# Expert value tiles streamed two per DMA, with the expert-index split reworked to match the new row layout

A Trainium2 kernel in raw Bass, reviewed for correctness before it was run.

## The reference

~~~python
import math
import jax, jax.numpy as jnp
from jax import lax
import numpy as np
D_MODEL = 1024
BATCH = 1
SEQ = 1024
DEPTH = 1
MEM_LEN = 256
LN_EPS = 1e-5
DN_ALPHA = (2.0 * DEPTH) ** 0.25
DN_BETA = (8.0 * DEPTH) ** -0.25
DIL_GROUPS = ((128, 1), (512, 4), (2048, 16))
N_DIL_GROUPS = 3
DIL_HEADS = 4
DIL_HEAD_DIM = 128
DIL_WIDTH = DIL_HEADS * DIL_HEAD_DIM
DIL_GROUP_COLS = N_DIL_GROUPS * DIL_HEADS * DIL_HEAD_DIM
DIL_QKV_COLS = 3 * DIL_GROUP_COLS
DIL_BLOCK = 128
REL_BUCKETS = 32
REL_MAX_DIST = 2048
HG_HEADS = 4
HG_DK = 128
HG_DV = 128
HG_WIDTH = HG_HEADS * HG_DV
HG_COLS = 4 * HG_WIDTH
HG_I_OFF = DIL_QKV_COLS + HG_WIDTH
HG_CHUNK = 64
MEM_HEADS = 4
MEM_HEAD_DIM = 128
MEM_WIDTH = MEM_HEADS * MEM_HEAD_DIM
N_BRANCHES = 3
GATE_COLS = N_BRANCHES * D_MODEL
IN_COLS = DIL_QKV_COLS + HG_COLS + MEM_WIDTH + GATE_COLS
IN_SPLITS = (DIL_QKV_COLS, DIL_QKV_COLS + HG_COLS, DIL_QKV_COLS + HG_COLS + MEM_WIDTH)
PEER_HEADS = 8
PEER_N_KEYS = 128
PEER_N_EXPERTS = PEER_N_KEYS * PEER_N_KEYS
PEER_DHALF = 128
PEER_DKEY = 2 * PEER_DHALF
PEER_TOPK = 16
PEER_TOK_BLOCK = 128
kernel_name = 'hybrid_dilated_hgrn2_mem_peer_deepnorm'
def _layer_norm(t, g, b):
    t32 = t.astype(jnp.float32)
    mu = jnp.mean(t32, axis=-1, keepdims=True)
    var = jnp.mean(jnp.square(t32 - mu), axis=-1, keepdims=True)
    return ((t32 - mu) * lax.rsqrt(var + LN_EPS) * g.astype(jnp.float32) + b.astype(jnp.float32)).astype(t.dtype)
def _t5_bucket(dist):
    max_exact = REL_BUCKETS // 2
    n = np.maximum(dist, 0)
    large = max_exact + (np.log(np.maximum(n, 1) / max_exact) / math.log(REL_MAX_DIST / max_exact)
                         * (REL_BUCKETS - max_exact)).astype(np.int32)
    large = np.minimum(large, REL_BUCKETS - 1)
    return np.where(n < max_exact, n, large).astype(np.int32)
def _dilated_group(q, k, v, bias_table, window, dilation):
    b, s, h, hd = q.shape
    span = dilation * DIL_BLOCK
    sp = -(-s // span) * span
    sub = sp // dilation
    nb = sub // DIL_BLOCK
    def to_blocks(t):
        t = jnp.pad(t, ((0, 0), (0, sp - s), (0, 0), (0, 0)))
        t = t.reshape(b, sub, dilation, h, hd).transpose(0, 2, 1, 3, 4)
        return t.reshape(b, dilation, nb, DIL_BLOCK, h, hd)
    def with_prev(t):
        prev = jnp.pad(t[:, :, :-1], ((0, 0), (0, 0), (1, 0), (0, 0), (0, 0), (0, 0)))
        return jnp.concatenate([prev, t], axis=3)
    qb = to_blocks(q)
    kb = with_prev(to_blocks(k))
    vb = with_prev(to_blocks(v))
    qi = np.arange(DIL_BLOCK)[:, None]
    kj = np.arange(2 * DIL_BLOCK)[None, :]
    delta = qi + DIL_BLOCK - kj
    in_window = (delta >= 0) & (delta <= window // dilation)
    rel = jnp.transpose(bias_table[_t5_bucket(delta * dilation)], (2, 0, 1)).astype(jnp.float32)
    not_first = np.arange(nb)[:, None, None] > 0
    valid = in_window[None] & (not_first | (kj >= DIL_BLOCK)[None])
    logits = jnp.einsum('brnqhd,brnkhd->brnhqk', qb, kb).astype(jnp.float32) * (hd ** -0.5) + rel[None, None, None]
    logits = jnp.where(valid[None, None, :, None], logits, -jnp.inf)
    lse = jax.nn.logsumexp(logits, axis=-1)
    p = jnp.exp(logits - lse[..., None])
    o = jnp.einsum('brnhqk,brnkhd->brnqhd', p.astype(v.dtype), vb)
    o = o.reshape(b, dilation, sub, h, hd).transpose(0, 2, 1, 3, 4).reshape(b, sp, h, hd)[:, :s]
    lse = lse.transpose(0, 1, 2, 4, 3).reshape(b, dilation, sub, h).transpose(0, 2, 1, 3).reshape(b, sp, h)[:, :s]
    return o, lse
def _dilated_attention(dil, rel_bias):
    b, s, _ = dil.shape
    dil = dil.reshape(b, s, 3, N_DIL_GROUPS, DIL_HEADS, DIL_HEAD_DIM)
    outs, lses = [], []
    for g_idx, (window, dilation) in enumerate(DIL_GROUPS):
        o_g, lse_g = _dilated_group(dil[:, :, 0, g_idx], dil[:, :, 1, g_idx], dil[:, :, 2, g_idx],
                                    rel_bias[:, g_idx * DIL_HEADS:(g_idx + 1) * DIL_HEADS], window, dilation)
        outs.append(o_g)
        lses.append(lse_g)
    w_groups = jax.nn.softmax(jnp.stack(lses, axis=0), axis=0)
    o = jnp.einsum('gbsh,gbshd->bshd', w_groups, jnp.stack(outs, axis=0).astype(jnp.float32))
    return o.reshape(b, s, DIL_WIDTH).astype(dil.dtype)
def _hgrn2(f_raw, i_in, q_in, g_in, lb, norm_w):
    b, s, _ = f_raw.shape
    n = s // HG_CHUNK
    def heads(t):
        return t.astype(jnp.float32).reshape(b, n, HG_CHUNK, HG_HEADS, -1).transpose(0, 3, 1, 2, 4)
    lbh = lb.astype(jnp.float32).reshape(HG_HEADS, 1, 1, HG_DK)
    f = lbh + (1.0 - lbh) * jax.nn.sigmoid(heads(f_raw))
    log_f = jnp.log(f)
    key = 1.0 - f
    qh = heads(q_in)
    ih = heads(i_in)
    a = jnp.cumsum(log_f, axis=3)
    a_mid = a[:, :, :, HG_CHUNK // 2 - 1:HG_CHUNK // 2]
    a_last = a[:, :, :, -1:]
    causal = np.tril(np.ones((HG_CHUNK, HG_CHUNK), dtype=bool))
    sc = jnp.einsum('bhncd,bhnsd->bhncs', qh * jnp.exp(a - a_mid), key * jnp.exp(a_mid - a))
    o_intra = jnp.einsum('bhncs,bhnsv->bhncv', jnp.where(causal, sc, 0.0), ih)
    upd = jnp.einsum('bhncd,bhncv->bhndv', key * jnp.exp(a_last - a), ih)
    decay = jnp.exp(a_last[:, :, :, 0])
    def step(state, inp):
        dec, u = inp
        return dec[..., None] * state + u, state
    init = jnp.zeros((b, HG_HEADS, HG_DK, HG_DV), jnp.float32)
    _, before = lax.scan(step, init, (jnp.moveaxis(decay, 2, 0), jnp.moveaxis(upd, 2, 0)))
    before = jnp.moveaxis(before, 0, 2)
    o_inter = jnp.einsum('bhncd,bhndv->bhncv', qh * jnp.exp(a), before)
    o = o_intra + o_inter
    o = o * lax.rsqrt(jnp.mean(o * o, axis=-1, keepdims=True) + LN_EPS)
    o = o.transpose(0, 2, 3, 1, 4).reshape(b, s, HG_WIDTH)
    o = o * norm_w.astype(jnp.float32) * jax.nn.silu(g_in.astype(jnp.float32))
    return o.astype(f_raw.dtype)
def _memory_attention(q_in, mem, w_mem_kv):
    b, s, _ = q_in.shape
    m = mem.shape[1]
    k, v = jnp.split(jnp.einsum('bmd,de->bme', mem, w_mem_kv), 2, axis=-1)
    q = q_in.reshape(b, s, MEM_HEADS, MEM_HEAD_DIM)
    k = k.reshape(b, m, MEM_HEADS, MEM_HEAD_DIM)
    v = v.reshape(b, m, MEM_HEADS, MEM_HEAD_DIM)
    logits = jnp.einsum('bshd,bmhd->bhsm', q, k).astype(jnp.float32) * (MEM_HEAD_DIM ** -0.5)
    p = jax.nn.softmax(logits, axis=-1)
    return jnp.einsum('bhsm,bmhd->bshd', p.astype(v.dtype), v).reshape(b, s, MEM_WIDTH)
def _peer(h, w_q, sub_keys, u_tab, v_tab):
    b, s, d = h.shape
    q = jnp.einsum('bsd,dk->bsk', h, w_q).reshape(b, s, PEER_HEADS, 2, PEER_DHALF)
    sc = jnp.einsum('bshpk,hpnk->bshpn', q, sub_keys).astype(jnp.float32)
    s1, i1 = lax.top_k(sc[..., 0, :], PEER_TOPK)
    s2, i2 = lax.top_k(sc[..., 1, :], PEER_TOPK)
    cand = (s1[..., :, None] + s2[..., None, :]).reshape(b, s, PEER_HEADS, PEER_TOPK * PEER_TOPK)
    cidx = (i1[..., :, None] * PEER_N_KEYS + i2[..., None, :]).reshape(b, s, PEER_HEADS, PEER_TOPK * PEER_TOPK)
    top, pos = lax.top_k(cand, PEER_TOPK)
    idx = jnp.take_along_axis(cidx, pos, axis=-1)
    gate = jax.nn.softmax(top, axis=-1)
    n_blk = (b * s) // PEER_TOK_BLOCK
    xb = h.reshape(n_blk, PEER_TOK_BLOCK, d)
    ib = idx.reshape(n_blk, PEER_TOK_BLOCK, PEER_HEADS * PEER_TOPK)
    gb = gate.reshape(n_blk, PEER_TOK_BLOCK, PEER_HEADS * PEER_TOPK).astype(h.dtype)
    def block(args):
        xt, it, gt = args
        act = jax.nn.gelu(jnp.einsum('td,ted->te', xt, u_tab[it]), approximate=False)
        return jnp.einsum('te,ted->td', gt * act, v_tab[it])
    return lax.map(block, (xb, ib, gb)).reshape(b, s, d)
def setup_inputs(seed: int = 0) -> dict:
    key = jax.random.key(seed)
    ks = jax.random.split(key, 18)
    f32 = jnp.float32
    def nrm(k, shape, scale):
        return jax.random.normal(k, shape, f32) * scale
    col_scale = np.ones((IN_COLS,), np.float32)
    col_scale[2 * DIL_GROUP_COLS:3 * DIL_GROUP_COLS] = DN_BETA
    col_scale[HG_I_OFF:HG_I_OFF + HG_WIDTH] = DN_BETA
    mem_scale = np.concatenate([np.ones((MEM_WIDTH,)), np.full((MEM_WIDTH,), DN_BETA)]).astype(np.float32)
    d_inv = D_MODEL ** -0.5
    return {
        'x': nrm(ks[0], (BATCH, SEQ, D_MODEL), 1.0),
        'mem': nrm(ks[1], (BATCH, MEM_LEN, D_MODEL), 1.0),
        'w_in': nrm(ks[2], (DEPTH, D_MODEL, IN_COLS), d_inv) * jnp.asarray(col_scale),
        'b_gate': nrm(ks[3], (DEPTH, GATE_COLS), 0.1),
        'w_mem_kv': nrm(ks[4], (DEPTH, D_MODEL, 2 * MEM_WIDTH), d_inv) * jnp.asarray(mem_scale),
        'rel_bias': nrm(ks[5], (REL_BUCKETS, N_DIL_GROUPS * DIL_HEADS), 0.3),
        'hgrn_lb': nrm(ks[6], (DEPTH + 1, HG_HEADS * HG_DK), 0.1),
        'hgrn_norm_w': 1.0 + nrm(ks[7], (DEPTH, HG_WIDTH), 0.05),
        'w_branch': nrm(ks[8], (DEPTH, N_BRANCHES, DIL_WIDTH, D_MODEL), DIL_WIDTH ** -0.5 * DN_BETA),
        'w_out': nrm(ks[9], (DEPTH, D_MODEL, D_MODEL), d_inv * DN_BETA),
        'ln1_g': 1.0 + nrm(ks[10], (DEPTH, D_MODEL), 0.05),
        'ln1_b': nrm(ks[11], (DEPTH, D_MODEL), 0.02),
        'w_peer_q': nrm(ks[12], (DEPTH, D_MODEL, PEER_HEADS * PEER_DKEY), d_inv),
        'peer_sub_keys': nrm(ks[13], (DEPTH, PEER_HEADS, 2, PEER_N_KEYS, PEER_DHALF), PEER_DHALF ** -0.5),
        'peer_u': nrm(ks[14], (DEPTH, PEER_N_EXPERTS, D_MODEL), d_inv),
        'peer_v': nrm(ks[15], (DEPTH, PEER_N_EXPERTS, D_MODEL), DN_BETA),
        'ln2_g': 1.0 + nrm(ks[16], (DEPTH, D_MODEL), 0.05),
        'ln2_b': nrm(ks[17], (DEPTH, D_MODEL), 0.02),
    }
def reference(x, mem, w_in, b_gate, w_mem_kv, rel_bias, hgrn_lb, hgrn_norm_w, w_branch, w_out,
              ln1_g, ln1_b, w_peer_q, peer_sub_keys, peer_u, peer_v, ln2_g, ln2_b):
    lb_layers = jnp.cumsum(jax.nn.softmax(hgrn_lb.astype(jnp.float32), axis=0), axis=0)
    h = x
    for layer in range(DEPTH):
        b, s, _ = h.shape
        proj = jnp.einsum('bsd,de->bse', h, w_in[layer])
        dil, hg, mem_q, gate_logits = jnp.split(proj, IN_SPLITS, axis=-1)
        a_out = _dilated_attention(dil, rel_bias)
        f_raw, i_in, q_in, g_in = jnp.split(hg, 4, axis=-1)
        b_out = _hgrn2(f_raw, i_in, q_in, g_in, lb_layers[layer], hgrn_norm_w[layer])
        c_out = _memory_attention(mem_q, mem, w_mem_kv[layer])
        branches = jnp.stack([a_out, b_out, c_out], axis=2)
        gates = jax.nn.sigmoid((gate_logits + b_gate[layer]).reshape(b, s, N_BRANCHES, D_MODEL))
        widened = jnp.einsum('bsgw,gwd->bsgd', branches, w_branch[layer])
        merged = jnp.sum(gates * widened, axis=2)
        mix = jnp.einsum('bsd,de->bse', merged, w_out[layer])
        h = _layer_norm(DN_ALPHA * h + mix, ln1_g[layer], ln1_b[layer])
        ffn = _peer(h, w_peer_q[layer], peer_sub_keys[layer], peer_u[layer], peer_v[layer])
        h = _layer_norm(DN_ALPHA * h + ffn, ln2_g[layer], ln2_b[layer])
    return h
_drawn_inputs = setup_inputs
def setup_inputs(seed=0):
    import zlib
    import numpy as np
    out = dict(_drawn_inputs(seed))
    spreads = {}
    factors = {'b_gate': 3.343, 'rel_bias': 3.58, 'hgrn_norm_w': 3.003, 'ln2_b': 2.881}
    for name, (base, spread) in spreads.items():
        noise = np.random.default_rng([zlib.crc32(name.encode()), seed]).standard_normal(out[name].shape)
        drawn = base * np.exp(spread * noise) if base else spread * noise
        out[name] = __import__('jax').numpy.asarray(drawn.astype(out[name].dtype))
    for name, factor in factors.items():
        out[name] = (out[name] * factor).astype(out[name].dtype)
    return out
~~~

## The kernel before

This version passed the check below.

Parts that the change does not touch are left out, as marked.

~~~python
import math
from contextlib import ExitStack
import numpy as np
import concourse.bass as bass
from concourse import mybir
F32 = mybir.dt.float32
F32R = mybir.dt.float32r
U32 = mybir.dt.uint32
ALU = mybir.AluOpType
ACT = mybir.ActivationFunctionType
AX = mybir.AxisListType.X
P = 128
S = 1024
D = 1024
KD = D // P
HALF = 512
NHALF = S // HALF
NB = HALF // P
NH = 4
G = 3
DIL = (1, 4, 16)
MEM = 256
CH = 64
NCH = HALF // CH
PH = 8
TOPK = 16
SLOTS = PH * TOPK
ALPHA = 2.0 ** 0.25
EPS = 1e-5
SCALE = 128.0 ** -0.5
NEG = -1e30
LOW = -3e38
BUCKETS = 32
BUCKET_MAX_DIST = 2048
NBLK = NHALF * NB
U_ROWS = 8
V_TILES = 4
TOK = 4
NTILE = P // 2
NSUB = P // TOK
HALF_T = NTILE // 2
ROWS = 2 * P
DOT_TILES = HALF_T - 4
TURN_TILE = HALF_T - 2
PICK_TILE = HALF_T // 2
E_ROWS = 4
E_GROUPS = SLOTS // E_ROWS
E_MID, E_OUT, E_PQ = 8, 8, 8
G_OUT = E_MID * (D // P) // E_ROWS
G_PQ = G_OUT + E_OUT * (D // P // 2) // E_ROWS
C_Q, C_K, C_V = 0, G * NH * P, 2 * G * NH * P
C_HG = 3 * G * NH * P
C_MQ = C_HG + 4 * NH * P
C_GATE = C_MQ + NH * P
HEAD_TILES = [("f", C_HG), ("i", C_HG + 512), ("hq", C_HG + 1024), ("g", C_HG + 1536), ("mq", C_MQ)]
for _g in range(G):
    HEAD_TILES += [(f"k{_g}", C_K + 512 * _g), (f"v{_g}", C_V + 512 * _g), (f"q{_g}", C_Q + 512 * _g)]
NT_HEAD = len(HEAD_TILES)
NT_MID = 6
T_MID = NH * NT_HEAD
T_OUT = T_MID + KD * NT_MID
T_PQ = T_OUT + KD
NT = T_PQ + 2 * PH
LATER = NT // 2 - T_MID // 2
# ... lines 65 to 77 left out
def shape_constants():
    onehot, mask = bucket_constants()
    s, c = np.arange(P)[:, None], np.arange(P)[None, :]
    causal = ((s <= c) & (s // CH == c // CH)).astype(np.uint32)
    resets = (np.arange(HALF) % CH != 0).astype(np.float32)
    return {
# ... lines 84 to 86 left out
        "c_causal": np.tile(causal, (1, NB)),
        "c_resets": np.tile(resets, (P, 1)),
        "c_mean": np.full((P, P), 1.0 / P, np.float32),
        "c_iota": np.tile(np.arange(TOPK, dtype=np.float32), (P, 1)),
        "c_keys": np.tile(np.arange(P + NTILE, dtype=np.float32) % P, (P, 1)),
# ... lines 92 to 117 left out
PE_HEAD = """P:f P:i P:hq P:g P:mq Ti P:k0 P:v0 sc P:q0 Tkl Tv0 u0 u1 P:k1 qk0a qk0b qma qmb P:v1 ho
P:q1 Tv1 p0p p0c lb0 P:k2 pmp pmc pvm qk1a qk1b P:v2 pv0 ms P:q2 Tv2 qk2a qk2b
p1p p1c lb1 pv1 p2p p2c lb2 pv2""".split()
JOBS = [n for n in PE_HEAD if ":" not in n]
DVE_HEAD = """fa key gm scan d1 inat qe ke d2 kl scm qa vt0 s0 s1 s2 s3 s4 s5 s6 s7 s8
# ... lines 123 to 125 left out
ACT_HEAD = """f i hq sg mq ln e1 e1n k0 e2 e3 kln q0 vn0 k1 x0_0 x0_1 x0_2 x0_3 ln0 xm_0 xm_1 xm_2 xm_3
pn0 sq q1 pnm vn1 vmh c0p lbc0 k2 cmp ovm x1_0 x1_1 x1_2 x1_3 ln1 ov0 pn1 rs rx q2 vn2 c1p lbc1
x2_0 x2_1 x2_2 x2_3 ln2 pn2 ov1 c2p lbc2 ov2 me er1 er2""".split()
TILE_EVAC = {"f": ("A", "f"), "i": ("A", "i"), "hq": ("A", "hq"), "g": ("V", "gm"), "mq": ("A", "mq")}
for _g in range(G):
    TILE_EVAC |= {f"k{_g}": ("A", f"k{_g}"), f"v{_g}": ("V", f"vt{_g}"), f"q{_g}": ("A", f"q{_g}")}
JOB_EVAC = {
# ... lines 133 to 141 left out
def layer(nc, A):
# ... lines 143 to 148 left out
    u_tab = A["peer_u"].rearrange("l e d -> (l e) d")
    v_tab = A["peer_v"].rearrange("l e d -> (l e) d")
    def dram(name, shape, dt=F32):
        return nc.dram_tensor(name, shape, dt, kind="Internal").ap()
# ... lines 153 to 165 left out
    with ctx:
        def sem(name):
            return ctx.enter_context(nc.semaphore(name))
        base = (nc.sbuf_base + 31) // 32 * 32
        top = [base, base]
        where = {}
        def at(name, shape, dt=F32, offset=None):
            size = (int(np.prod(shape[1:])) * 4 + 31) // 32 * 32
            if offset is None:
                offset = top[0]
            top[0] = offset + size
# ... lines 177 to 251 left out
        bmv = at("bmv", [P, NB, 4])
        def topk_tiles(tag, offset, rest=None):
            t = Tiles()
            t.skt = at("skt" + tag, [P, 2 * PH, P], offset=offset)
# ... lines 256 to 266 left out
            t.pos = at("pos" + tag, [P, PH, TOPK], U32)
            if rest is not None:
                assert top[0] <= rest + 2 * D * 4
                top[0] = follow
# ... lines 271 to 293 left out
        u_ring = at("u_ring", [P, U_ROWS, D])
        v_ring = at("v_ring", [P, V_TILES, D])
        h1 = at("h1", [P, D])
        res2 = at("res2", [P, D])
        g2 = at("g2", [P, D])
        b2 = at("b2", [P, D])
        pidx = [at(f"pidx{i}", [P, SLOTS], U32) for i in range(2)]
        pgate = [at(f"pgate{i}", [P, SLOTS]) for i in range(2)]
        by_slot = at("by_slot", [P, 3, P])
# ... lines 303 to 306 left out
        assert top[0] <= where["coefe"]
        key_u = at("key_u", [P, 2, SLOTS], U32, offset=where["hot2_0"])
        key_f = at("key_f", [P, 2, SLOTS], offset=where["hot2_1"])
        coef = coefe
        tk_tiles.append(topk_tiles("_own", where["table"] + 3 * HALF_T * P * 4, where["g2"]))
        assert top[0] <= where["table"] + 4 * HALF_T * P * 4
        ps = [ctx.enter_context(nc.psum_tensor(f"ps{i}", [P, HALF], F32)) for i in range(6)]
        h1_up = ctx.enter_context(nc.psum_tensor("h1_up", [P, 2, HALF], F32))
        ps += [h1_up[:, c, :] for c in range(2)]
        PJ = [0, 1, 6]
# ... lines 317 to 332 left out
        PE = Steps(sem("pe_head"), PE_HEAD)
        V = Steps(sem("dve_head"), DVE_HEAD)
        AC = Steps(sem("act_head"), ACT_HEAD)
        BY = {"A": AC, "V": V}
        edge_in = [sem(f"edge_in{g}") for g in range(G)]
        spilled = [sem(f"spilled{g}") for g in range(G)]
        MP = Steps(sem("mid_pe"), "G0 B0 G1 B1 G2 B2".split())
        MA = Steps(sem("mid_act"), "s0 s1 s2".split())
        MV = Steps(sem("mid_dve"), "g0 g1 a1 g2 a2 hi lo".split())
        OP = Steps(sem("out_pe"), "O0 O1 T0 T1".split())
        OA = Steps(sem("out_act"), "c0 c1".split())
        OV = Steps(sem("out_dve"), "r0 r1".split())
        res_in = sem("res_in")
        LV = Steps(sem("ln_dve"), [f"st{tb}" for tb in range(NB)] + [f"ag{tb}" for tb in range(NB)] + ["ep", "rc"]
                   + [f"{n}{tb}" for n in ("nm", "sg", "sb") for tb in range(NB)])
        LA = Steps(sem("ln_act"), ["sq"])
        h1_out = sem("h1_out")
        XP = Steps(sem("xt_pe"), [f"t{k}" for k in range(KD)])
        XA = Steps(sem("xt_act"), [f"hi{k}" for k in range(KD)])
        XV = Steps(sem("xt_dve"), [f"lo{k}" for k in range(KD)])
        QP = Steps(sem("pq_pe"), "Q0 Q1".split())
        QA = Steps(sem("pq_act"), "c0 c1".split())
        TP = Steps(sem("topk_pe"), [f"s{q}" for q in range(4)])
        TA = Steps(sem("topk_act"), ["ex"])
        TK = Steps(sem("topk_dve"), [f"{n}{q}" for q in range(4) for n in
                   "max at rest max2 at2 indf cand cmax cat crest cmax2 cat2 pos1_ pos2_ posf eq in got idx gsub".split()]
                   + "gsum grec gate".split())
        qs_in = [sem(f"qs_in{i}") for i in range(2)]
        qp_out = [sem(f"qp_out{i}") for i in range(2)]
        o_split = sem("o_split")
        tk_in, tk_out = sem("tk_in"), sem("tk_out")
        e_blk = sem("e_blk")
        e_in = [sem(f"e_in{s}") for s in range(E_ROWS)]
        e_idx, e_moved = sem("e_idx"), sem("e_moved")
        e_dots = sem("e_dots")
        e_raised = sem("e_raised")
        e_gelu = sem("e_gelu")
        zero_set = sem("zero_set")
        par_in = sem("par_in")
        pk_in = [sem(f"pk_in{i}") for i in range(2)]
        h1_in, h1_raised = sem("h1_in"), sem("h1_raised")
        res2_in = sem("res2_in")
        u_in = [sem(f"u_in{i}") for i in range(U_ROWS)]
        v_in = [sem(f"v_in{i}") for i in range(V_TILES)]
        v_used = sem("v_used")
        u_dots, u_gelu, u_coef = sem("u_dots"), sem("u_gelu"), sem("u_coef")
        key_split, key_ready = sem("key_split"), sem("key_ready")
        hot_one, hot_ready, hot_scaled = sem("hot_one"), sem("hot_ready"), sem("hot_scaled")
        turned, paired, build_out = sem("turned"), sem("paired"), sem("build_out")
        closed, summed = sem("closed"), sem("summed")
        FA = Steps(sem("fin_act"), ["sq"], seed=0)
        FV = Steps(sem("fin_dve"), "st ag ep rc nm sg sb".split(), seed=0)
        p_out = sem("p_out")
        block = ctx.enter_context(nc.Block())
        def psum_by_residue(t, dil):
            return t.rearrange("p (j r) -> p r j", r=dil)
        def grouped(t, dil):
            return t.rearrange("p (r j) -> p r j", r=dil)
        def apart(eng):
            eng.sem_inc(waited, 1)
        def dots_before(n, k):
            return SLOTS * (n - 1) + k
        def turn_item(n):
            return (NSUB + 1) * n
        def pair_item(n, sub):
            return (NSUB + 1) * n + 1 + sub
        def build_bank(item):
            return ps[4 + item % 2]
        def first_row(n):
            return HALF_T * ((7 + 5 * n) % 8)
        def row_of(n, i1):
            return (first_row(n) + (i1 + NTILE * (n % 2)) % P) % ROWS
        def tile_key(p, i):
            late = i // HALF_T
            return i % HALF_T + HALF_T * (((0, 3), (2, 1))[p % 2][late])
# ... lines 408 to 415 left out
        TOPK_TILE = HALF_T // 2
        def topk_at(tile):
            c = tile - TOPK_TILE
            return (c // 16, c // 4 % 4, c % 4) if 0 <= c < 16 * NB else None
        def score_bank(tb, q):
            return (2 if TOPK_TILE + 16 * tb + 4 * q < NTILE else 4) + q % 2
# ... lines 422 to 427 left out
        SETUP_DMAS = 16 * (2 + 2 * NH + 4 * NH + 3)
# ... lines 429 to 431 left out
        def _(sp):
# ... lines 433 to 581 left out
                    mid_weight(LATER, 0, t)
                with sp.Fori(1, KD) as j:
                    for t in range(NT_MID):
                        mid_weight(LATER, j, t)
                late_weights(1, LATER)
            for hf in range(NHALF):
                if hf == 0:
                    first_half()
                else:
                    second_half()
                sp.wait_ge(stage, 3 * boundary(hf, 3))
                sp.dma_start(h1_d[NB * hf:NB * hf + NB].rearrange("b p d -> p b d"), res[:, :, :]).then_inc(h1_out, 16)
                sp.wait_ge(h1_out, 16 * (hf + 1))
                if hf == 0:
                    load_x(1)
                else:
                    sp.wait_ge(stage, 3 * boundary(1, 4))
            def load_picks(n):
                sp.dma_start(pidx[n % 2][:, :], idx_d[n]).then_inc(pk_in[n % 2], 16)
                sp.dma_start(pgate[n % 2][:, :], gate_d[n]).then_inc(pk_in[n % 2], 16)
            def load_h1(n):
                sp.dma_start(h1[:, :], h1_d[n]).then_inc(h1_in, 16)
            def load_values(p, i):
                j = NTILE * p + i
                first = P * tile_key(p, i)
                sp.wait_ge(v_used, j + 1)
                sp.dma_start(v_ring[:, j % V_TILES, :], v_tab[first:first + P, :]).then_inc(v_in[j % V_TILES], 16)
            load_picks(0)
            load_picks(1)
            load_h1(1)
            load_topk(1)
            load_queries(1, 0, 0)
            load_queries(1, 0, 1)
            for p in range(NBLK + 1):
                for i in range(NTILE):
                    part = topk_at(NTILE * p + i + 3)
                    if part and part[2] == 0 and part[:2] > (0, 1):
                        load_queries(1, *part[:2])
                    if p == 0 and i == 4:
                        sp.wait_ge(turned, 1)
                        load_picks(2)
                        sp.wait_ge(h1_raised, 1)
                        load_h1(2)
                        sp.dma_start(res2[:, :], h1_d[0]).then_inc(res2_in, 16)
                    if i == PICK_TILE + HALF_T and p + 3 < NBLK:
                        sp.wait_ge(h1_raised, p + 2)
                        load_h1(p + 3)
                        if p == 1:
                            sp.wait_ge(tk_out, 32 * NB * 2 + 32)
                            sp.dma_start(g2[:, :], A["ln2_g"].to_broadcast([P, D])).then_inc(par_in, 16)
                            sp.dma_start(b2[:, :], A["ln2_b"].to_broadcast([P, D])).then_inc(par_in, 16)
                        sp.wait_ge(turned, p + 2)
                        load_picks(p + 3)
                    if i == 24 and p >= 2:
                        sp.wait_ge(FV.sem, FV.after("sb", p - 2))
                        sp.dma_start(out_d[0, P * (p - 2):P * (p - 1), :], res2[:, :]).then_inc(p_out, 16)
                    if i == 44 and p >= 2:
                        sp.wait_ge(p_out, 16 * (p - 1))
                        sp.dma_start(res2[:, :], h1_d[p - 1]).then_inc(res2_in, 16)
                    load_values(p, i)
            sp.wait_ge(FV.sem, FV.after("sb", NBLK - 1))
            sp.dma_start(out_d[0, P * (NBLK - 1):P * NBLK, :], res2[:, :]).then_inc(p_out, 16)
            sp.wait_ge(p_out, 16 * NBLK)
        @block.gpsimd
        def _(pool):
            for b in range(2):
                pool.sem_inc(w_split[b], 2)
            pool.memset(zero1[:, :], 0.0).then_inc(zero_set, 1)
            pool.wait_ge(zero_set, 1)
            def split_lo_only(b, m, k=KD):
                pool.wait_ge(w_split[b], 2 * m + 3)
                pool.tensor_tensor(out=w_lo[b][:, 0:k, :], in0=w_raw[b][:, 0:k, :], in1=w_hi[b][:, 0:k, :].bitcast(F32),
                                   op=ALU.subtract).then_inc(w_split[b], 1)
            def split_hi_lo(b, m):
                pool.wait_ge(w_landed[b], 16 * m + 16)
                pool.wait_ge(w_used[b], m + 1)
                apart(pool)
                pool.wait_ge(w_saved[b], 32 * m + 32)
                pool.tensor_tensor(out=w_hi[b][:, :, :], in0=w_raw[b][:, :, :],
                                   in1=zero1[:, :].unsqueeze(2).to_broadcast([P, KD, P]), op=ALU.add).then_inc(w_split[b], 1)
                split_lo_only(b, m)
            def u_rows(first, last, group, slot):
                for k in range(first, last):
                    s, r, g = k % E_ROWS, k // E_ROWS % 2, group + k // E_ROWS
                    pool.wait_ge(e_dots, E_ROWS * g + s + 1)
                    if s == 0:
                        pool.wait_ge(e_blk, 48)
                        pool.tensor_copy(icole[:, r, :], pidxe[:, bass.ds(slot + k, E_ROWS)]).then_inc(e_idx, 1)
                        pool.wait_ge(e_idx, g + 1)
                    apart(pool)
                    pool.indirect_dma_start(out=e_ring[:, s, :], out_offset=None, in_=u_tab,
                                            in_offset=bass.IndirectOffsetOnAxis(ap=icole[:, r, s:s + 1], axis=0)).then_inc(e_in[s], 16)
            with pool.Fori(0, NH) as h:
# ... lines 675 to 694 left out
            for n in range(1, NBLK):
                pool.wait_ge(pk_in[n % 2], 32 * (n // 2) + 32)
                for k in range(SLOTS):
                    pool.wait_ge(u_dots, dots_before(n, k) + 1)
                    pool.indirect_dma_start(
                        out=u_ring[:, k % U_ROWS, :], out_offset=None, in_=u_tab,
                        in_offset=bass.IndirectOffsetOnAxis(ap=pidx[n % 2][:, k:k + 1], axis=0)).then_inc(u_in[k % U_ROWS], 16)
        @block.tensor
        def _(pe):
# ... lines 704 to 707 left out
            for b in range(2):
                pe.sem_inc(hi_used[b], 1)
            pe.sem_inc(v_used, V_TILES)
            pe.wait_ge(const_in, 176)
            pe.transpose(ps[0][:, 0:36], rows36[:, :], ident[0:36, 0:36]).then_inc(setup_pe, 1)
# ... lines 713 to 743 left out
            def tile(n, hi, lo, k_n, out, ready=False):
# ... lines 745 to 749 left out
                for k in range(k_n):
                    first = pe.matmul(out, w_hi[b][:, k, :], hi[:, k, :], start=(k == 0), stop=False)
                    if k == 0:
                        first.then_inc(w_used[1 - b], 1)
                    pe.matmul(out, w_hi[b][:, k, :], lo[:, k, :], start=False, stop=False)
                if ready:
# ... lines 756 to 979 left out
            def turn(n):
                pe.wait_ge(key_ready, n + 1)
                pe.wait_ge(u_coef, n + 1)
                item = turn_item(n)
                if item >= 2:
                    pe.wait_ge(build_out, item - 1)
                transposes(build_bank(item), [key_f[:, 0, :], key_f[:, 1, :], coef[:, :]]).then_inc(turned, 1)
            def raise_h1(n):
                pe.wait_ge(h1_in, 16 * n)
                for c in range(2):
                    last = pe.matmul(h1_up[:, c, :], ident[:, :], h1[:, HALF * c:HALF * c + HALF], start=True, stop=True)
                last.then_inc(h1_raised, 1)
            def pair(n, sub):
                item = pair_item(n, sub)
                pe.wait_ge(hot_ready, NSUB * n + sub + 1)
                pe.wait_ge(hot_scaled, NSUB * n + sub + 1)
                if item >= 2:
                    pe.wait_ge(build_out, item - 1)
                for m in range(TOK):
                    last = pe.matmul(build_bank(item)[:, P * m:P * m + P], hot2[sub % 2][:, m, :], hot1[sub % 2][:, m, :], start=True, stop=True)
                last.then_inc(paired, 1)
            def values_of(p, i):
                j = NTILE * p + i
                i1 = tile_key(p, i)
                pe.wait_ge(v_in[j % V_TILES], 16 * (j // V_TILES) + 16)
                for n in range(max(p - 1, 0), min(p, NBLK - 1) + 1):
                    if n == p and i == 0:
                        pe.wait_ge(build_out, pair_item(p, NSUB - 1) + 1)
                        if p >= 2:
                            pe.wait_ge(summed, p - 1)
                        elif p == 1:
                            pe.wait_ge(TK.sem, TK.after("rest3", NB + 2))
                    for c in range(2):
                        last = pe.matmul(ps[2 * (n % 2) + c][:, :], table[:, row_of(n, i1), :], v_ring[:, j % V_TILES, HALF * c:HALF * c + HALF],
                                         start=(n == p and i == 0), stop=(n == p - 1 and i == NTILE - 1))
                        if n == p - 1 and i == NTILE - 1 and c == 1:
                            last.then_inc(closed, 1)
                if i < NTILE - 1 or p < NBLK:
                    last.then_inc(v_used, 1)
            turn(0)
            raise_h1(1)
            for sub in range(NSUB):
                pair(0, sub)
            for p in range(NBLK + 1):
                for i in range(NTILE):
                    part = topk_at(NTILE * p + i)
                    if part and part[2] == 0:
                        tb, q = part[:2]
                        if p == 1:
# ... lines 1029 to 1351 left out
        def _(dve):
# ... lines 1353 to 1371 left out
            dve.wait_ge(setup_act, 2)
            dve.tensor_tensor(out=lbc[:, 20:24], in0=lbc[:, 8:12], in1=lbc[:, 12:16], op=ALU.add).then_inc(setup_dve, 1)
            dve.wait_ge(setup_dve, 5)
            dve.reciprocal(lbc[:, 20:24], lbc[:, 20:24]).then_inc(setup_dve, 1)
# ... lines 1376 to 1389 left out
            def norm(mark, step, it, rows, stats, mv, gain, shift, sqrt_done):
# ... lines 1391 to 1396 left out
                dve.wait_ge(step.sem, step.after("ag", it))
                dve.tensor_scalar(out=mv[:, 2:3], in0=mv[:, 1:2], scalar1=EPS, scalar2=None, op0=ALU.add).then_inc(*mark("ep"))
                sqrt_done()
                dve.reciprocal(mv[:, 3:4], mv[:, 3:4]).then_inc(*mark("rc"))
# ... lines 1401 to 1404 left out
                dve.wait_ge(step.sem, step.after("sg", it))
                dve.tensor_tensor(out=rows, in0=rows, in1=shift, op=ALU.add).then_inc(*mark("sb"))
            def topk(hf, tb, q, part, bank):
                tk, it = tk_tiles[hf], NB * hf + tb
# ... lines 1409 to 1430 left out
                elif part == 1:
# ... lines 1432 to 1442 left out
                    dve.tensor_tensor(out=tk.cand[:, :, :, :], in0=both[:, :, 0, :].unsqueeze(3).to_broadcast([P, 2, TOPK, TOPK]),
                                      in1=both[:, :, 1, :].unsqueeze(2).to_broadcast([P, 2, TOPK, TOPK]), op=ALU.add).then_inc(*mark("cand"))
                elif part == 2:
                    m("cand")
# ... lines 1447 to 1465 left out
                else:
                    md("cat2")
                    dve.tensor_scalar(out=tk.posu[:, :, 0, :], in0=tk.pos[:, heads, :], scalar1=4, scalar2=None, op0=ALU.logical_shift_right).then_inc(*mark("pos1_"))
                    dve.tensor_scalar(out=tk.posu[:, :, 1, :], in0=tk.pos[:, heads, :], scalar1=TOPK - 1, scalar2=None, op0=ALU.bitwise_and).then_inc(*mark("pos2_"))
                    md("pos2_")
                    dve.tensor_copy(tk.posf[:, :, :, :], tk.posu[:, :, :, :]).then_inc(*mark("posf"))
# ... lines 1472 to 1479 left out
                    md("in")
                    dve.tensor_reduce(out=tk.got[:, :, :, :].rearrange("p h t k -> p (h t k)"), in_=tk.pick[:, :, :], axis=AX, op=ALU.add).then_inc(*mark("got"))
                    md("got")
                    if q == 0:
                        dve.wait_ge(tk_out, 32 * it + 32)
                    dve.scalar_tensor_tensor(out=tk.idxu[:, 2 * TOPK * q:2 * TOPK * (q + 1)].rearrange("p (h k) -> p h k", h=2),
                                             in0=tk.got[:, :, 0, :], scalar=float(P), in1=tk.got[:, :, 1, :],
                                             op0=ALU.mult, op1=ALU.add).then_inc(*mark("idx"))
                    dve.tensor_tensor(out=tk.gex[:, heads, :], in0=tk.best[:, heads, :],
                                      in1=tk.best[:, heads, 0:1].to_broadcast([P, 2, TOPK]), op=ALU.subtract).then_inc(*mark("gsub"))
            def topk_gates(hf, tb):
                tk, it = tk_tiles[hf], NB * hf + tb
                dve.wait_ge(TA.sem, TA.after("ex", it))
                dve.tensor_reduce(out=tk.gsm[:, 0, :], in_=tk.gex[:, :, :], axis=AX, op=ALU.add).then_inc(*TK.mark("gsum"))
                dve.wait_ge(TK.sem, TK.after("gsum", it))
                dve.reciprocal(tk.gsm[:, 1, :], tk.gsm[:, 0, :]).then_inc(*TK.mark("grec"))
                dve.wait_ge(TK.sem, TK.after("grec", it))
                dve.tensor_tensor(out=tk.gout[:, :].rearrange("p (h k) -> p h k", h=PH), in0=tk.gex[:, :, :],
                                  in1=tk.gsm[:, 1, :].unsqueeze(2).to_broadcast([P, PH, TOPK]), op=ALU.mult).then_inc(*TK.mark("gate"))
            def e_rows(first, last, group, slot):
                for k in range(first, last):
                    s, r, g = k % E_ROWS, k // E_ROWS % 2, group + k // E_ROWS
                    if s == 0:
# ... lines 1503 to 1505 left out
                    dve.tensor_tensor_reduce(out=e_ring[:, s, :], in0=e_ring[:, s, :], in1=h1_up[:, :, :].rearrange("p c n -> p (c n)"), scale=1.0, scalar=0.0,
                                             op0=ALU.mult, op1=ALU.add, accum_out=dotse[:, r, s:s + 1]).then_inc(e_dots, 1)
                    if s == E_ROWS - 1:
                        dve.wait_ge(e_dots, E_ROWS * g + 2 * E_ROWS)
                        dve.tensor_copy(coefe[:, bass.ds(slot + k - s, E_ROWS)], dotse[:, r, :]).then_inc(e_moved, 1)
            def e_gates():
                dve.wait_ge(e_gelu, 1)
                dve.tensor_tensor(out=coefe[:, :], in0=coefe[:, :], in1=pgatee[:, :], op=ALU.mult).then_inc(u_coef, 1)
            for hf in range(NHALF):
# ... lines 1515 to 1525 left out
                with dve.Fori(0, NH) as h:
# ... lines 1527 to 1543 left out
                    def logit(step, g, blocks, src, table):
                        dve.scalar_tensor_tensor(out=prob[1 if g == 2 else 0][:, blocks, :],
                                                 in0=src, scalar=SCALE, in1=table, op0=ALU.mult, op1=ALU.add).then_inc(*V.mark(step))
                    def softmax_scale(g, tag):
                        a(f"x{tag}_3")
# ... lines 1549 to 1565 left out
                    dve.tensor_scalar(out=hf_[:, :], in0=hf_[:, :], scalar1=lbc[:, head_col(28)], scalar2=lbc[:, head_col(24)],
                                      op0=ALU.mult, op1=ALU.add).then_inc(*V.mark("fa"))
                    beside(0)
                    beside(1)
                    me("fa")
                    dve.tensor_scalar(out=hkey[:, :], in0=hf_[:, :], scalar1=-1.0, scalar2=1.0, op0=ALU.mult, op1=ALU.add).then_inc(*V.mark("key"))
                    a("sg")
                    tt("gm", hg[:, :], ps[PJ[3 % len(PJ)]][:, :], hg[:, :], ALU.mult)
# ... lines 1574 to 1576 left out
                    a("e3", 1)
                    dve.tensor_tensor_scan(out=ha[:, :], data0=resets[:, :], data1=hlf[:, :], initial=0.0, op0=ALU.mult, op1=ALU.add).then_inc(*V.mark("scan"))
                    me("scan")
                    tt("d1", chunks(hlf), chunks(ha), at_chunk(ha, CH // 2 - 1), ALU.subtract)
# ... lines 1581 to 1600 left out
                    for c in range(NCH):
# ... lines 1602 to 1605 left out
                        dve.scalar_tensor_tensor(out=out, in0=chain[:, c, :], scalar=he3[:, CH * c + CH - 1:CH * c + CH],
                                                 in1=job(f"u{c % 2}")[:, P * (c // 2):P * (c // 2) + P], op0=ALU.mult, op1=ALU.add).then_inc(*V.mark(f"s{c + 1}"))
                    beside(7)
                    dve.wait_ge(edge_in[0], edge_value(0, hf, h))
# ... lines 1610 to 1620 left out
                    me("mxmb")
                    dve.tensor_scalar(out=stat[:, 3, 0, :], in0=stat[:, 3, 3, :], scalar1=-SCALE, scalar2=None, op0=ALU.mult).then_inc(*V.mark("nmm"))
                    beside(9)
                    v_tokens(1, 9)
# ... lines 1625 to 1670 left out
                    a("me")
                    tt("e1", msum[:, :], lseb[:, 0, :], lseb[:, 1, :], ALU.add)
                    me("e1")
                    tt("e2", msum[:, :], msum[:, :], lseb[:, 2, :], ALU.add)
                    tt("ew", og[:, :, :], og[:, :, :], lseb[:, :, :], ALU.mult)
                    me("ew")
                    tt("ea1", og[:, 0, :], og[:, 0, :], og[:, 1, :], ALU.add)
                    me("ea1")
                    tt("ea2", og[:, 0, :], og[:, 0, :], og[:, 2, :], ALU.add)
                    me("ea2")
                    a("er2")
# ... lines 1682 to 1690 left out
                with dve.Fori(0, KD) as j:
# ... lines 1692 to 1694 left out
                    for b in range(3):
# ... lines 1696 to 1702 left out
                        if b:
                            m(f"g{b}")
                            dve.tensor_tensor(out=macc[:, 0, :], in0=macc[:, 0, :], in1=macc[:, 1, :], op=ALU.add).then_inc(*MV.mark(f"a{b}"))
                            m(f"a{b}")
                    if hf == 1:
# ... lines 1708 to 1715 left out
                with dve.Fori(0, KD // 2) as e:
                    it = KD // 2 * hf + e
                    for t in range(2):
# ... lines 1719 to 1722 left out
                        dve.scalar_tensor_tensor(out=r, in0=r, scalar=ALPHA, in1=ps[2 + t][:, :].rearrange("p (b c) -> p b c", b=NB),
                                                 op0=ALU.mult, op1=ALU.add).then_inc(*OV.mark(f"r{t}"))
                dve.wait_ge(OV.sem, OV.after("r1", KD // 2 * (hf + 1) - 1))
                for tb in range(NB):
# ... lines 1727 to 1733 left out
                dve.wait_ge(LV.sem, LV.after(f"ag{NB - 1}", hf))
                dve.tensor_scalar(out=bmv[:, :, 2:3], in0=bmv[:, :, 1:2], scalar1=EPS, scalar2=None, op0=ALU.add).then_inc(*LV.mark("ep"))
                dve.wait_ge(LA.sem, LA.after("sq", hf))
                dve.reciprocal(bmv[:, :, 3:4], bmv[:, :, 3:4]).then_inc(*LV.mark("rc"))
                for tb in range(NB):
                    dve.wait_ge(LV.sem, LV.after("rc", hf))
                    dve.tensor_scalar(out=res[:, tb, :], in0=res[:, tb, :], scalar1=bmv[:, tb, 0:1], scalar2=bmv[:, tb, 3:4],
                                      op0=ALU.subtract, op1=ALU.mult).then_inc(*LV.mark(f"nm{tb}"))
                for tb in range(NB):
                    dve.wait_ge(LV.sem, LV.after(f"nm{tb}", hf))
                    dve.tensor_tensor(out=res[:, tb, :], in0=res[:, tb, :], in1=ln_g[:, :], op=ALU.mult).then_inc(*LV.mark(f"sg{tb}"))
                for tb in range(NB):
                    dve.wait_ge(LV.sem, LV.after(f"sg{tb}", hf))
                    dve.tensor_tensor(out=res[:, tb, :], in0=res[:, tb, :], in1=ln_b[:, :], op=ALU.add).then_inc(*LV.mark(f"sb{tb}"))
                split_lo(2 * hf + 1)
                cross(dve, boundary(hf, 3))
                if hf == 1:
                    with dve.Fori(0, PH // 2) as e:
                        e_rows(0, E_PQ, G_PQ + E_PQ // E_ROWS * e, E_ROWS * G_PQ + E_PQ * e)
                    e_gates()
                cross(dve, boundary(hf, 4))
                if hf == 0:
                    cross(dve, boundary(hf, 5))
            def split_keys(n):
                dve.wait_ge(pk_in[n % 2], 32 * (n // 2) + 32)
                if n:
                    dve.wait_ge(turned, n)
                    dve.wait_ge(paired, NSUB * n)
                dve.tensor_scalar(out=key_u[:, 0, :], in0=pidx[n % 2][:, :], scalar1=7, scalar2=None, op0=ALU.logical_shift_right)
                dve.tensor_scalar(out=key_u[:, 1, :], in0=pidx[n % 2][:, :], scalar1=P - 1, scalar2=None, op0=ALU.bitwise_and).then_inc(key_split, 1)
                dve.wait_ge(key_split, n + 1)
                dve.tensor_copy(key_f[:, :, :], key_u[:, :, :]).then_inc(key_ready, 1)
            def hots(n, sub):
                t0 = TOK * sub
                def of(a):
                    return by_slot[:, a, t0:t0 + TOK].unsqueeze(2).to_broadcast([P, TOK, P])
                def numbers(first):
                    return keys[:, first:first + P].unsqueeze(1).to_broadcast([P, TOK, P])
                if sub == 0:
                    dve.wait_ge(build_out, turn_item(n) + 1)
                if NSUB * n + sub >= 2:
                    dve.wait_ge(paired, NSUB * n + sub - 1)
                dve.tensor_tensor(out=hot1[sub % 2][:, :, :], in0=numbers(NTILE * (n % 2)), in1=of(0), op=ALU.is_equal).then_inc(hot_one, 1)
                dve.tensor_tensor(out=hot2[sub % 2][:, :, :], in0=numbers(0), in1=of(1), op=ALU.is_equal).then_inc(hot_ready, 1)
            def dot(n, k):
                if k == 0:
                    dve.wait_ge(h1_raised, n)
                dve.wait_ge(u_in[k % U_ROWS], 16 * (dots_before(n, k) // U_ROWS) + 16)
                dve.tensor_tensor_reduce(out=u_ring[:, k % U_ROWS, :], in0=u_ring[:, k % U_ROWS, :], in1=h1_up[:, :, :].rearrange("p c n -> p (c n)"),
                                         scale=1.0, scalar=0.0, op0=ALU.mult, op1=ALU.add, accum_out=coef[:, k:k + 1]).then_inc(u_dots, 1)
            def coefficients(n):
                dve.wait_ge(u_gelu, n)
                dve.tensor_tensor(out=coef[:, :], in0=coef[:, :], in1=pgate[n % 2][:, :], op=ALU.mult).then_inc(u_coef, 1)
            def add_rows(n):
                dve.wait_ge(closed, n + 1)
                dve.wait_ge(res2_in, 16 * n + 16)
                for c in range(2):
                    r = res2[:, HALF * c:HALF * c + HALF]
                    last = dve.scalar_tensor_tensor(out=r, in0=r, scalar=ALPHA, in1=ps[2 * (n % 2) + c][:, :], op0=ALU.mult, op1=ALU.add)
                last.then_inc(summed, 1)
            def finish(n, part):
# ... lines 1795 to 1799 left out
                elif part == 1:
                    dve.wait_ge(FV.sem, FV.after("st", n))
                    dve.bn_aggr(out=bmv2[:, 0:2], in_=bst2[:, :, :]).then_inc(*FV.mark("ag"))
                    dve.wait_ge(FV.sem, FV.after("ag", n))
                    dve.tensor_scalar(out=bmv2[:, 2:3], in0=bmv2[:, 1:2], scalar1=EPS, scalar2=None, op0=ALU.add).then_inc(*FV.mark("ep"))
                elif part == 2:
                    dve.wait_ge(FA.sem, FA.after("sq", n))
# ... lines 1807 to 1814 left out
                else:
                    dve.wait_ge(FV.sem, FV.after("sg", n))
                    dve.tensor_tensor(out=res2[:, :], in0=res2[:, :], in1=b2[:, :], op=ALU.add).then_inc(*FV.mark("sb"))
            split_keys(0)
            for sub in range(NSUB):
                hots(0, sub)
                dot(1, sub)
            for p in range(NBLK + 1):
                for i in range(NTILE):
# ... lines 1824 to 1837 left out
                    if n < NBLK and i - NTILE * (i >= HALF_T) < DOT_TILES:
                        now = i - NTILE * (i >= HALF_T)
                        first = SLOTS // 4 if n == 1 and i == 0 else 0 if i == HALF_T else dots_by(n, now - 1)
                        for k in range(first, dots_by(n, now)):
                            dot(n, k)
                    if p + 1 < NBLK:
# ... lines 1844 to 1850 left out
_INS = ["x", "mem", "w_in", "b_gate", "w_mem_kv", "rel_bias", "hgrn_lb", "hgrn_norm_w", "w_branch", "w_out",
        "ln1_g", "ln1_b", "w_peer_q", "peer_sub_keys", "peer_u", "peer_v", "ln2_g", "ln2_b"]
def kernel(**inputs):
# ... lines 1854 to 1858 left out
    aps = {n[3:]: nc.dram_tensor(n, a.shape, mybir.dt.from_np(a.dtype), kind="ExternalInput").ap() for n, a in arrays.items()}
    aps["out"] = nc.dram_tensor("out_0", (1, S, D), F32, kind="ExternalOutput").ap()
# ... lines 1861 to 1864 left out
~~~

## The change

The value table is streamed to the tensor engine in half as many DMAs. Each DMA brings two neighbouring 128-row tiles, and every partition reads two consecutive table rows as one 8 KiB run. Row `2p + b` of a 256-row pair now sits in partition `p` of tile `b`, so the key split sends the index's low bit into the tile number and the next seven bits into the partition number. The ring semaphores and waits are recounted per pair.

~~~diff
--- before.py
+++ after.py
@@ -372,9 +372,9 @@
         pk_in = [sem(f"pk_in{i}") for i in range(2)]
         h1_in, h1_raised = sem("h1_in"), sem("h1_raised")
         res2_in = sem("res2_in")
         u_in = [sem(f"u_in{i}") for i in range(U_ROWS)]
-        v_in = [sem(f"v_in{i}") for i in range(V_TILES)]
+        v_in = [sem(f"v_in{i}") for i in range(V_TILES // 2)]
         v_used = sem("v_used")
         u_dots, u_gelu, u_coef = sem("u_dots"), sem("u_gelu"), sem("u_coef")
         key_split, key_ready = sem("key_split"), sem("key_ready")
         hot_one, hot_ready, hot_scaled = sem("hot_one"), sem("hot_ready"), sem("hot_scaled")
@@ -602,11 +602,11 @@
             def load_h1(n):
                 sp.dma_start(h1[:, :], h1_d[n]).then_inc(h1_in, 16)
             def load_values(p, i):
                 j = NTILE * p + i
-                first = P * tile_key(p, i)
-                sp.wait_ge(v_used, j + 1)
-                sp.dma_start(v_ring[:, j % V_TILES, :], v_tab[first:first + P, :]).then_inc(v_in[j % V_TILES], 16)
+                first, slot = P * tile_key(p, i), j % V_TILES
+                sp.wait_ge(v_used, j + 2)
+                sp.dma_start(v_ring[:, slot:slot + 2, :], v_tab[first:first + 2 * P, :].rearrange("(p b) d -> p b d", b=2)).then_inc(v_in[slot // 2], 16)
             load_picks(0)
             load_picks(1)
             load_h1(1)
             load_topk(1)
@@ -637,9 +637,10 @@
                         sp.dma_start(out_d[0, P * (p - 2):P * (p - 1), :], res2[:, :]).then_inc(p_out, 16)
                     if i == 44 and p >= 2:
                         sp.wait_ge(p_out, 16 * (p - 1))
                         sp.dma_start(res2[:, :], h1_d[p - 1]).then_inc(res2_in, 16)
-                    load_values(p, i)
+                    if i % 2 == 0:
+                        load_values(p, i)
             sp.wait_ge(FV.sem, FV.after("sb", NBLK - 1))
             sp.dma_start(out_d[0, P * (NBLK - 1):P * NBLK, :], res2[:, :]).then_inc(p_out, 16)
             sp.wait_ge(p_out, 16 * NBLK)
         @block.gpsimd
@@ -1000,9 +1001,9 @@
                 last.then_inc(paired, 1)
             def values_of(p, i):
                 j = NTILE * p + i
                 i1 = tile_key(p, i)
-                pe.wait_ge(v_in[j % V_TILES], 16 * (j // V_TILES) + 16)
+                pe.wait_ge(v_in[j % V_TILES // 2], 16 * (j // V_TILES) + 16)
                 for n in range(max(p - 1, 0), min(p, NBLK - 1) + 1):
                     if n == p and i == 0:
                         pe.wait_ge(build_out, pair_item(p, NSUB - 1) + 1)
                         if p >= 2:
@@ -1758,12 +1759,15 @@
                 dve.wait_ge(pk_in[n % 2], 32 * (n // 2) + 32)
                 if n:
                     dve.wait_ge(turned, n)
                     dve.wait_ge(paired, NSUB * n)
-                dve.tensor_scalar(out=key_u[:, 0, :], in0=pidx[n % 2][:, :], scalar1=7, scalar2=None, op0=ALU.logical_shift_right)
-                dve.tensor_scalar(out=key_u[:, 1, :], in0=pidx[n % 2][:, :], scalar1=P - 1, scalar2=None, op0=ALU.bitwise_and).then_inc(key_split, 1)
-                dve.wait_ge(key_split, n + 1)
-                dve.tensor_copy(key_f[:, :, :], key_u[:, :, :]).then_inc(key_ready, 1)
+                dve.tensor_scalar(out=key_u[:, 0, :], in0=pidx[n % 2][:, :], scalar1=7, scalar2=2 * P - 2, op0=ALU.logical_shift_right, op1=ALU.bitwise_and)
+                dve.tensor_scalar(out=key_u[:, 1, :], in0=pidx[n % 2][:, :], scalar1=1, scalar2=P - 1, op0=ALU.logical_shift_right, op1=ALU.bitwise_and).then_inc(key_split, 1)
+                dve.wait_ge(key_split, 2 * n + 1)
+                dve.tensor_copy(key_f[:, :, :], key_u[:, :, :])
+                dve.tensor_scalar(out=key_u[:, 0, :], in0=pidx[n % 2][:, :], scalar1=1, scalar2=None, op0=ALU.bitwise_and).then_inc(key_split, 1)
+                dve.wait_ge(key_split, 2 * n + 2)
+                dve.tensor_tensor(out=key_f[:, 0, :], in0=key_f[:, 0, :], in1=key_u[:, 0, :], op=ALU.add).then_inc(key_ready, 1)
             def hots(n, sub):
                 t0 = TOK * sub
                 def of(a):
                     return by_slot[:, a, t0:t0 + TOK].unsqueeze(2).to_broadcast([P, TOK, P])
~~~

## The check

The check is the build for the chip, then a run in the instruction-level simulator with its race detector on. The run must end, and the outputs must be finite and agree with the reference within bounds. The ways it can end:

A. it passes
B. a data race: two accesses to the same memory (SBUF, PSUM or DRAM) that nothing orders, a PSUM bank conflict among them
C. a semaphore race: a wait that different increments can meet, or an increment or clear that is not ordered with a wait and can change what the wait sees
D. deadlock or hang: instructions wait on each other for ever, whether the build finds the cycle, the simulator stops, or the run times out
E. NaN or inf turns up in an output or on the way
F. wrong values: finite, but they differ from the reference by more than the check allows
G. a read of memory that was never written or still holds another tile's data, or an access out of bounds
H. the build refuses the kernel: no space, an operand or instruction that the hardware rules do not allow, or a check of the builder such as low-precision accumulation
I. the chip stops the program with an error

## The review, before the run

**Layout against keys.** The DMA view `"(p b) d -> p b d", b=2` puts expert `first + 2p + b` in partition p of slot `slot + b`.
- For even `i`, `tile_key` is even, because `HALF_T` = 32. `i` and `i+1` lie in the same half, so their keys are consecutive.
- The tile key must be `((e >> 7) & 254) + (e & 1)` and the partition key `(e >> 1) & 127`.
- The new code computes these with `scalar2=2 * P - 2`, `scalar2=P - 1` and the final add.
- Check e = 16383: tile 126 + 1 = 127, partition 127. The pair starts at 126·128 = 16128, and 16128 + 254 + 1 = 16383.
- `row_of`, `hots` and `table` use only these keys, so they stay consistent. The u gather still uses the raw `pidx`. The sums are regrouped only at rounding level.

**Ring counts.** `v_used` is seeded with `V_TILES` = 4.
- Loading tiles j and j+1 overwrites j−4 and j−3, so the load needs 4 + (j−3) + 1 = j + 2, as written.
- The last pair, j = 574, needs 576. That is 4 plus tiles 0 to 571, and the missing increment on the final tile does not matter.
- `slot` is 0 or 2, so `slot:slot + 2` stays in bounds.
- `v_in[slot // 2]` gains 16 for every four tiles. Both tiles of a pair wait for `16 * (j // V_TILES) + 16`.
- The next DMA on that semaphore needs tile j+1 used, so two in-flight DMAs never share a semaphore.

**Deadlock on SP.** The blocking services at i = 4, 24, 44 and 48 fall on even i, where tiles through j−1 are already issued, as before.
- Query loads fall on odd indices, three tiles ahead of their use.
- The stricter wait at even i needs tile j−3 used. That tile is already loaded and does not depend on the next query load.

**Key buffers.** `key_u` and `key_f` overlay `hot2_0` and `hot2_1`. Each is 1 KiB per partition inside 2 KiB.
- The waits on `turned` and `paired` still guard the overlay.
- `pidx` is refilled only after `turned`. That follows `key_ready`, which now follows the third read of `pidx`.

**key_split counts.** There are two increments per n and waits for `2 * n + 1` and `2 * n + 2`. Only DVE is shown touching this semaphore.
- The final add reads the `key_f` written by a `tensor_copy` that carries no increment.
- The following `tensor_scalar` increments on completion, so its count covers the copy.
- The old code relied on the same thing: its first shift had no increment, and the second one's count covered it.
- PE's `key_ready` covers `key_f[:, 1, :]` in the same way.

**Least trusted place.** `dve.tensor_copy(key_f[:, :, :], key_u[:, :, :])` is followed at once by a `tensor_scalar` that rewrites `key_u[:, 0, :]`, with no wait between them.
- This is a write after read on one in-order engine.
- The hazard measured in the Trainium skill's "VectorE: DVE Perf Modes" is a read after write. Here the earlier op streams its input ahead of the later op's output, so the values should be right.
- It fails only if the race detector demands a semaphore for same-engine write after read.
- `dotse` in `e_rows` is double-buffered, which happens to avoid that pattern, so the kernel as shown does not prove it allowed.
- Every read after write in the new sequence does have a wait.

**Dtypes.** Shift then AND are both raw-bit operations on U32 input and output. The final `tensor_tensor` mixes F32 and U32 under an arithmetic add. The engine converts inputs to fp32, and 0 to 127 is exact. A builder refusal is a small risk.

**NaN and unwritten memory.** Both slots of a pair are filled before the semaphore reaches its value. `key_u` and `key_f` are fully written before they are read.

Chances: A 63%, B 25%, C 2%, D 2%, E 1%, F 3%, G 1%, H 3%, I 0%.

Forecast: A

## The result

The version failed with a data race.

~~~text
RaceCondition: Single-core race (core 0)
WRITE(key_u_184) without proper synchronization with prior op READ(key_u_184) which is DVE instruction #1661, but this WRITE is only synchronized with DVE instructions through #1660.
Prior Instruction I-18739 : DVE TensorCopy wait:S[key_split]>=1 out=[dt.float32@key_f_185_set:[[256, 128], [1, 256]]] in=[dt.uint32@key_u_184_set:[[256, 128], [1, 256]]] 
Current Instruction I-18740 : DVE TensorScalarPtr out=[dt.uint32@key_u_184_set:[[256, 128], [1, 128]]] in=[dt.uint32@pidx0_173_set:[[128, 128], [1, 128]], 1] op0=AluOpType.bitwise_and reverse0=False op1=AluOpType.bypass reverse1=False apply_transpose=False is_tensor_scalar_addr=False is_scalar_tensor_tensor=False is_tensor_tensor_scan=False negate_second_output=False  update:S[key_split]++1
~~~

## The repair

A later version passed the same check. Against the failing version:

~~~diff
--- before.py
+++ after.py
@@ -1756,22 +1756,23 @@
                 if hf == 0:
                     cross(dve, boundary(hf, 5))
             def split_keys(n):
                 dve.wait_ge(pk_in[n % 2], 32 * (n // 2) + 32)
                 if n:
                     dve.wait_ge(turned, n)
                     dve.wait_ge(paired, NSUB * n)
                 dve.tensor_scalar(out=key_u[:, 0, :], in0=pidx[n % 2][:, :], scalar1=7, scalar2=2 * P - 2, op0=ALU.logical_shift_right, op1=ALU.bitwise_and)
                 dve.tensor_scalar(out=key_u[:, 1, :], in0=pidx[n % 2][:, :], scalar1=1, scalar2=P - 1, op0=ALU.logical_shift_right, op1=ALU.bitwise_and).then_inc(key_split, 1)
-                dve.wait_ge(key_split, 2 * n + 1)
-                dve.tensor_copy(key_f[:, :, :], key_u[:, :, :])
+                dve.wait_ge(key_split, 3 * n + 1)
+                dve.tensor_copy(key_f[:, :, :], key_u[:, :, :]).then_inc(key_split, 1)
+                dve.wait_ge(key_split, 3 * n + 2)
                 dve.tensor_scalar(out=key_u[:, 0, :], in0=pidx[n % 2][:, :], scalar1=1, scalar2=None, op0=ALU.bitwise_and).then_inc(key_split, 1)
-                dve.wait_ge(key_split, 2 * n + 2)
+                dve.wait_ge(key_split, 3 * n + 3)
                 dve.tensor_tensor(out=key_f[:, 0, :], in0=key_f[:, 0, :], in1=key_u[:, 0, :], op=ALU.add).then_inc(key_ready, 1)
             def hots(n, sub):
                 t0 = TOK * sub
                 def of(a):
                     return by_slot[:, a, t0:t0 + TOK].unsqueeze(2).to_broadcast([P, TOK, P])
                 def numbers(first):
                     return keys[:, first:first + P].unsqueeze(1).to_broadcast([P, TOK, P])
                 if sub == 0:
                     dve.wait_ge(build_out, turn_item(n) + 1)
~~~

## Why

**The fault.** The changed `split_keys` uses `key_u[:, 0, :]` twice in one trip, first for the tile bits and then for the low bit. These two instructions stand next to each other:

`dve.tensor_copy(key_f[:, :, :], key_u[:, :, :])`

`dve.tensor_scalar(out=key_u[:, 0, :], in0=pidx[n % 2][:, :], scalar1=1, scalar2=None, op0=ALU.bitwise_and).then_inc(key_split, 1)`

The first reads both halves of `key_u`. The second overwrites the first half. The copy carries no increment, and no wait stands between the two, so this write after read on the Vector engine is ordered by program order alone. The race detector does not accept that as ordering.

**How the message comes about.** The copy waits for `S[key_split]>=1`, and `2 * n + 1` equals 1 only for n = 0. The source `pidx0` agrees with that, so this is the call `split_keys(0)`.

- The second shift brings `key_split` to 1. After that wait, Vector work up to and including that shift is known to be finished.
- The copy comes next and is #1661 in the message. The last synchronised instruction, #1660, fits the second shift just before it.
- The low-bit `tensor_scalar` is printed with no wait. It inherits only what the copy's wait established, so it is synchronised through #1660 and not with the read in #1661.
- The printed regions overlap. The copy reads 2 × 128 elements in each partition, and the low-bit write covers 128 of them.

The old `split_keys` had no such pair. It wrote each half of `key_u` once, waited, and copied.

**The repair.** Two lines remove the race. The copy gains `.then_inc(key_split, 1)`, and `dve.wait_ge(key_split, 3 * n + 2)` is placed before the low-bit operation. The write then cannot start before the copy's completion is counted.

The other two changed waits only recount. A trip now makes three increments: the second shift reaches `3 * n + 1`, the copy `3 * n + 2` and the low-bit operation `3 * n + 3`. The next trip's first wait, `3 * (n + 1) + 1`, continues the sequence. With the old values the first wait would have passed too early from the second trip on, and the last one already in the first trip, where the copy's increment would have met `2 * n + 2`.

This adds a real ordering, so it is more than a way to quiet the detector.

**What has nothing to do with it.** The paired DMA in `load_values`, its wait `j + 2`, the halved `v_in` list, the `i % 2 == 0` guard, the wait in `values_of` and the shift and mask constants are all unchanged by the repair. The later version passed with them.

**What is not settled.** The failing run stopped at the first trip, so it says nothing about the final add into `key_f[:, 0, :]`. In the failing version that add was to be covered by the low-bit operation's count standing in for the earlier copy. The old code used the same cumulative form, with a first shift that had no increment, and passed. The form is therefore probably sound here too, but this instance was not run. Writing the low bit to a separate buffer would also remove the write after read; not run.

## On a chip

Nothing shown settles whether a chip would give wrong keys here. The Trainium skill's "VectorE: DVE Perf Modes" measures stale data for a read after write with no semaphore and says that a next op which is not held starts before the pipe has emptied, but it measures no write after read between two instructions. Since the copy starts reading before the later instruction does, the detector's objection may be the only effect.

## The review in hindsight

The review named the exact pair of instructions, called it the "Least trusted place", and gave the mechanism: a write after read "with no wait between them". It put 25% on B and forecast A.

The step that misled the forecast is "the earlier op streams its input ahead of the later op's output, so the values should be right." That answers a question about values, and nothing printed contradicts it. The check also runs a race detector, which asks whether something orders the two accesses. The review named that condition, "It fails only if the race detector demands a semaphore for same-engine write after read", and judged it the less likely case.

The review itself said "the kernel as shown does not prove it allowed". That sentence leaves the suspicion open, and no line of code closed it afterwards. What the code did show was waits between dependent Vector instructions: the wait on `key_split` before the copy in the old `split_keys`, and the one before the final add in the new version. Both guard a read after write, so they show that program order on one engine is not relied on there; they raise the suspicion for a write after read but do not settle it.

No count covered the copy's completion before the overwrite, and the review had in effect said so; what it lacked was the detector's rule for this case.

The layout arithmetic, the ring counts and the argument that the low-bit count covers the copy for the final add were not contradicted. The later version passed with the layout and ring code unchanged.

## What to carry to other kernels

When a change reuses a scratch buffer within a sequence, list its readers as well as its writers, and ask which semaphore count proves each reader finished before the next write. In these runs program order on the Vector engine did not satisfy the race detector for a write after read, even between neighbouring instructions. In this code an instruction without an increment was covered by a later one's count, and such a count comes too late for the instruction that follows at once. When an increment is added to a shared semaphore, recount every wait on it for all trips.
